# A change to a kernel

A Trainium2 kernel in Tile for eight cores. Each change is traced through the code before it is run; then its result is given, and at the end why.

## The inputs

From the reference program:

~~~python
D_MODEL = 1024
BATCH = 1
SEQ = 1024
DEPTH = 1
CHUNK = 64
MIX_WIDTH = D_MODEL
CONV_WIDTH = MIX_WIDTH // 2
RET_WIDTH = MIX_WIDTH - CONV_WIDTH
RET_HEADS = 4
RET_HEAD_DIM = RET_WIDTH // RET_HEADS
CONV_KERNEL = 31
D_FF = 4 * D_MODEL
ROPE_BASE = 10000.0
EPS = 1e-6
IN_WIDTH = 2 * CONV_WIDTH + 4 * RET_WIDTH
kernel_name = "hybrid_conv_retention_encoder"
_first_inputs = setup_float32
_narrow_inputs = setup_float32
_drawn_inputs = setup_float32
def setup_float32(seed: int = 0) -> dict:
    key = jax.random.key(0)
    ks = jax.random.split(key, 16)
    f32 = jnp.float32
    nrm = lambda k, shape, scale: jax.random.normal(k, shape, f32) * scale
    return {
        "x": nrm(ks[0], (BATCH, SEQ, D_MODEL), 1.0),
        "norm1_g": 1.0 + nrm(ks[1], (DEPTH, D_MODEL), 0.02),
        "w_in": nrm(ks[2], (DEPTH, D_MODEL, IN_WIDTH), D_MODEL ** -0.5),
        "conv_w": nrm(ks[3], (DEPTH, CONV_KERNEL, CONV_WIDTH), CONV_KERNEL ** -0.5),
        "conv_b": nrm(ks[4], (DEPTH, CONV_WIDTH), 0.02),
        "conv_ln_g": 1.0 + nrm(ks[5], (DEPTH, CONV_WIDTH), 0.02),
        "conv_ln_b": nrm(ks[6], (DEPTH, CONV_WIDTH), 0.02),
        "ret_norm_g": 1.0 + nrm(ks[7], (DEPTH, RET_WIDTH), 0.02),
        "w_out": nrm(ks[8], (DEPTH, MIX_WIDTH, D_MODEL), MIX_WIDTH ** -0.5),
        "norm2_g": 1.0 + nrm(ks[9], (DEPTH, D_MODEL), 0.02),
        "w_ff1": nrm(ks[10], (DEPTH, D_MODEL, D_FF), D_MODEL ** -0.5),
        "w_ff2": nrm(ks[11], (DEPTH, D_FF, D_MODEL), D_FF ** -0.5),
        "final_g": 1.0 + nrm(ks[12], (D_MODEL,), 0.02),
    }
def setup_float32(seed=0):
    import zlib
    import numpy as np
    out = dict(_first_inputs(seed))
    spreads = {}
    factors = {'norm1_g': 2.859,
     'conv_b': 15.958,
     'conv_ln_g': 46.488,
     'conv_ln_b': 52.475,
     'ret_norm_g': 20.415,
     'norm2_g': 10.484,
     'final_g': 8.263}
    for name, (base, spread) in spreads.items():
        noise = np.random.default_rng([zlib.crc32(name.encode()), seed]).standard_normal(out[name].shape)
        drawn = base * np.exp(spread * noise) if base else spread * noise
        out[name] = __import__('jax').numpy.asarray(drawn.astype(out[name].dtype))
    for name, factor in factors.items():
        out[name] = (out[name] * factor).astype(out[name].dtype)
    return out
def setup_float32(seed=0):
    out = dict(_narrow_inputs(seed))
    wider = {'conv_ln_g': 4.18, 'conv_ln_b': 3.82, 'ret_norm_g': 3.73, 'final_g': 3.23}
    for name, times in wider.items():
        mean = out[name].mean()
        out[name] = (mean + times * (out[name] - mean)).astype(out[name].dtype)
    return out
def setup_float32(seed=0):
    import zlib
    import numpy as np
    out = dict(_drawn_inputs(seed))
    spreads = {}
    factors = {}
    for name, (base, spread) in spreads.items():
        noise = np.random.default_rng([zlib.crc32(name.encode()), seed]).standard_normal(out[name].shape)
        drawn = base * np.exp(spread * noise) if base else spread * noise
        out[name] = __import__('jax').numpy.asarray(drawn.astype(out[name].dtype))
    for name, factor in factors.items():
        out[name] = (out[name] * factor).astype(out[name].dtype)
    return out
def setup_inputs():
    return {k: jnp.asarray(v).astype(jnp.bfloat16) for k, v in setup_float32(0).items()}
~~~

## The kernel

This version passes the check below. Lines that stand in the diff are not repeated here, as marked.

~~~python
import numpy as np
import ml_dtypes
import concourse.bass as bass
from concourse import mybir
from concourse.libnrt import (
    get_dma_mask_from_physical,
    logical_to_physical_core_id,
    PhysicalAddress,
)
BF = mybir.dt.bfloat16
F32 = mybir.dt.float32
ALU = mybir.AluOpType
ACTF = mybir.ActivationFunctionType
ENG = mybir.EngineType
EPS = 1e-6
S, D, H, HD = 1024, 1024, 4, 128
NT = 31
P = 128
FF_LOC = 2048
def input_shard_spec():
    return {
        "w_ff1": (None, None, "hbm"),
        "w_ff2": (None, "hbm", None),
    }
TA = 128 + 64 + 16 + 24 + 62
TB = 512 + 512 + 256
def _tables():
    pos = np.arange(S, dtype=np.float64)
    inv = 10000.0 ** (-np.arange(0, HD, 2, dtype=np.float64) / HD)
    ang = pos[:, None] * inv[None, :]
    lg = np.log(1.0 - np.exp2(-5.0 - np.arange(H, dtype=np.float64)))
    gq = np.exp(lg[None, :] * (pos[:, None] - 512.0))
    gk = np.exp(-lg[None, :] * (pos[:, None] - 512.0)) * HD ** -0.5
    j = np.arange(P)[:, None]
    i = np.arange(P)[None, :]
    ta = np.zeros((8, P, TA))
    tb = np.zeros((8, P, TB))
    for r in range(8):
        par = r % 2
        blocks = (r, r ^ 1)
        heads = (2 * par, 2 * par + 1)
        cs, sn = [], []
        for gt in (gk, gq):
            for b in blocks:
                rows = slice(b * P, (b + 1) * P)
                for h in heads:
                    cs.append(np.cos(ang[rows]) * gt[rows, h : h + 1])
                    sn.append(np.sin(ang[rows]) * gt[rows, h : h + 1])
        dm = []
        for h in heads:
            same = (j // 64) == (i // 64)
            dm.append(np.where(i >= j, 1.0, np.where(same, np.exp(2.0 * lg[h] * (j - i)), 0.0)))
        tb[r] = np.concatenate(cs + sn + dm, axis=1)
        mask = np.zeros((P, 16))
        for s in range(8):
            mask[:, s] = float(s % 2 == par and s // 2 < r // 2)
        mask[0:32, 8] = float(blocks[0] > 0)
        mask[32:64, 8] = float(blocks[1] > 0)
# ... lines 59 to 65 stand in the diff
        sel = np.zeros((P, 62))
        for a in range(2):
            for t in range(NT):
                sel[t * 4 + 2 * par + a, a * NT + t] = 0.5
        ta[r] = np.concatenate([np.eye(P), np.tile(np.eye(64), (2, 1)), mask, perm, sel], axis=1)
    f = ml_dtypes.bfloat16
    return ta.reshape(8 * P, TA).astype(f), tb.reshape(8 * P, TB).astype(f)
def _peer(arm, rank):
    base = arm.logical - arm.logical % 8
    phys = logical_to_physical_core_id(base + rank, arm.node_id_4, trn_type="TRN2")
    pa = PhysicalAddress.from_phys(phys % 128, node_id=arm.node_id_4)
    mask = get_dma_mask_from_physical(arm.pa.phys, pa.phys)
    return pa, mask
def kernel(tc, ins, outs):
    nc = tc.nc
    out = outs[0]
    V, A, G, T = nc.vector, nc.scalar, nc.gpsimd, nc.tensor
    MUL, ADD, SUB = ALU.mult, ALU.add, ALU.subtract
    groups = [list(range(8))]
    ta_np, tb_np = _tables()
    taba = nc.inline_tensor(ta_np, name="taba")
    tabb = nc.inline_tensor(tb_np, name="tabb")
    pid = nc.partition_id()
    par = pid % 2
    npar = (pid + 1) % 2
    row0 = pid * P
    prow0 = (pid // 2) * 256 + npar * P
    halo0 = ((pid + 7) % 8) * P + 96
    phalo0 = (((pid // 2) * 2 + npar + 7) % 8) * P + 96
    x = ins["x"]
    w_in = ins["w_in"][0]
    def gate(ins_, *after):
        for a in after:
            tc.add_manual_dep(
                ins_.ins,
                a.ins.name,
                mybir.DependencyInfo(mybir.DependencyClass.Sync, mybir.DependencyReason.DATA),
                reason="load after",
            )
    from contextlib import ExitStack
    with ExitStack() as es:
        es.enter_context(nc.allow_low_precision("bf16 matmul operands"))
        wp = es.enter_context(tc.tile_pool(name="wp", bufs=1))
        sp = es.enter_context(tc.tile_pool(name="sp", bufs=1))
        rp = es.enter_context(tc.tile_pool(name="rp", bufs=2))
        pm = es.enter_context(tc.tile_pool(name="pm", bufs=4, space=bass.MemoryType.PSUM))
        pt = es.enter_context(tc.tile_pool(name="pt", bufs=2, space=bass.MemoryType.PSUM))
        pc = es.enter_context(tc.tile_pool(name="pc", bufs=1, space=bass.MemoryType.PSUM))
        def bank(name):
            return pm.tile([P, 512], F32, name=name, tag="mm")
        def tbank(name):
            return pt.tile([P, 8, P], BF, name=name, tag="tp")
# ... lines 118 to 124 stand in the diff
        gat = S_([P, 8, D], "gat")
        es.enter_context(
            tc.manual_schedule(engines={ENG.PE, ENG.Activation, ENG.DVE, ENG.SP})
        )
        ca = S_([P, TA], "ca")
        cb = S_([P, TB], "cb")
# ... lines 131 to 137 stand in the diff
        wg = wp.tile([P, 8, 256], BF, name="wg")
        wag = wp.tile([P, 8, 2, 256], BF, name="wag", tag="wag")
        wo = wp.tile([P, 8, D], BF, name="wo")
        w1 = wp.tile([P, 8, FF_LOC], BF, name="w1")
        w2 = wp.tile([P, 16, D], BF, name="w2")
        ld = nc.sync.dma_start
        ld(out=xo[:, 0], in_=x[0, bass.ds(row0, P), :])
# ... lines 145 to 192 stand in the diff
            sems=7,
        ) as cc:
            s_state, s_c, s_r, s_h, s_f, s_g0, s_g1 = cc.sems
            def to_peer(dst, src, sem):
                for arm in tc.SwitchCoreId(engines=[ENG.Pool], n=128):
                    pa, mask = _peer(arm, (arm.logical % 8) ^ 1)
                    cc.remote_dma(dst, src, remote_sem=sem, pid=pa.pnc, routing_id=pa.rid, dma_engine_mask=mask)
                    cc.wait_inc(sem, mask.bit_count(), acquire=[dst])
            pwm = bank("pwm")
            for _ in range(7):
                T.matmul(pwm[:], zer[:, 0:P], zer[:], start=True, stop=True)
            tp1 = bank("tp1")
            T.matmul(tp1[:, 0:8], n1r[:], ident[0:8, 0:8], start=True, stop=True)
# ... lines 206 to 232 stand in the diff
                    w64[:, ct],
                    r64.unsqueeze(1).to_broadcast([P, NT, 64]),
                    wT[:, ct].unsqueeze(2).to_broadcast([P, NT, 64]),
                    MUL,
                )
            kq = S_([P, 8, P], "kq")
            rot = S_([P, 8, P], "rot")
            tA = S_([P, 8, P], "tA")
            tB = S_([P, 8, P], "tB")
            vb = S_([P, 4, P], "vb")
            def rotary(sl):
                q4 = kq[:, sl].rearrange("p h (t c) -> p h t c", t=2)
                a4 = tA[:, sl].rearrange("p h (t c) -> p h t c", t=2)
                b4 = tB[:, sl].rearrange("p h (t c) -> p h t c", t=2)
                o4 = rot[:, sl].rearrange("p h (t c) -> p h t c", t=2)
                c3, s3 = cosT[:, sl], sinT[:, sl]
                V.tensor_tensor(a4, q4, c3.unsqueeze(2).to_broadcast([P, 4, 2, 64]), MUL)
                V.tensor_tensor(b4[:, :, 0, :], q4[:, :, 1, :], s3, MUL)
                V.tensor_tensor(b4[:, :, 1, :], q4[:, :, 0, :], s3, MUL)
                V.tensor_tensor(o4[:, :, 0, :], a4[:, :, 0, :], b4[:, :, 0, :], SUB)
                V.tensor_tensor(o4[:, :, 1, :], a4[:, :, 1, :], b4[:, :, 1, :], ADD)
            def flat(ap):
                return ap.rearrange("p a c -> p (a c)")
            for b in range(2):
                pkv = bank("pkv")
                for k in range(8):
                    T.matmul(
                        pkv[:],
                        xg[:, k, b * 160 + 32 : b * 160 + 160],
                        wkv[:, k].rearrange("p t c -> p (t c)"),
# ... lines 263 to 285 stand in the diff
                    T.matmul(
                        pq[:, b * 256 : b * 256 + 256],
                        xg[:, k, b * 160 + 32 : b * 160 + 160],
                        wq[:, k, :],
                        start=k == 0,
# ... lines 291 to 297 stand in the diff
            for h in range(2):
                for b in range(2):
                    T.matmul(
                        pT[:, h * P : (h + 1) * P], rot[:, 2 * b + h, :], vb[:, 2 * b + h, :], start=b == 0, stop=b == 1
                    )
            for c in range(4):
                T.matmul(pS[:, c * P : (c + 1) * P], rot[:, c, :], vb[:, c, :], start=True, stop=True)
            st_mine = S_([P, 256], "st_mine")
            A.activation(st_mine[:], pT[:, 0:256], ACTF.Copy)
            inc_s = cc.remote_dma_broadcast_einops(
                sall[:], st_mine[:], remote_sem=s_state, repeat="R p f -> S p R f"
            )
            trig_s = cc.last_trigger
            cc.wait_inc(s_state, inc_s, acquire=[sall[:]])
            for a, base in ((2, 512), (3, 512), (0, 0), (1, 0)):
                off = (par if a % 2 == 0 else npar) * 256 + base
                d = ld(
                    out=wo[:, 2 * a : 2 * a + 2, :],
                    in_=ins["w_out"][0][bass.ds(off, 256), :].rearrange("(k p) c -> p k c", p=P),
                )
                gate(d, trig_s)
            w1s = ins["w_ff1"][0].rearrange("(k p) c -> p k c", p=P)
            w2s = ins["w_ff2"][0].rearrange("(k p) c -> p k c", p=P)
            for f in range(2):
                ld(out=w1[:, :, f * 512 : (f + 1) * 512], in_=w1s[:, :, f * 512 : (f + 1) * 512])
            mI = S_([P, 8, P], "mI")
            G.tensor_tensor(
                mI[:], ident.unsqueeze(1).to_broadcast([P, 8, P]), msk[:, 0:8].unsqueeze(2).to_broadcast([P, 8, P]), MUL
            )
# ... lines 327 to 343 stand in the diff
            qkT = S_([P, 8, P], "qkT")
            for ct in range(2):
                pag = [bank("pga"), bank("pgb")]
                for half in (1, 0):
                    for k in range(8):
                        T.matmul(
                            pag[half][:, 0:320],
                            wag[:, k, half, ct * P : (ct + 1) * P],
                            xg[:, k, :],
                            start=k == 0,
                            stop=k == 7,
                        )
# ... lines 356 to 368 stand in the diff
            for c in range(4):
                T.matmul(psc[:, c * P : (c + 1) * P], qkT[:, c, :], qkT[:, 4 + c, :], start=True, stop=True)
            sm = S_([P, 4, P], "sm")
            V.tensor_tensor(
                sm[:].rearrange("p (b h) c -> p b (h c)", b=2),
                psc[:].rearrange("p (b h c) -> p b (h c)", b=2, c=P),
                flat(dm).unsqueeze(1).to_broadcast([P, 2, 256]),
# ... lines 376 to 385 stand in the diff
                    for i in range(2):
                        jj = t % 2
                        last = T.matmul(
                            pcv[i][64 * jj : 64 * jj + 64, ct, :],
                            w64[64 * i : 64 * i + 64, ct, t, :],
                            h3[64 * i : 64 * i + 64, :, 2 + t : 2 + t + P],
                            start=t < 2,
                            stop=t >= NT - 2,
# ... lines 394 to 408 stand in the diff
                for k in range(8):
                    T.matmul(
                        pg[:, b * 256 : b * 256 + 256],
                        xg[:, k, b * 160 + 32 : b * 160 + 160],
                        wg[:, k, :],
                        start=k == 0,
# ... lines 415 to 421 stand in the diff
                hs = slice(c * P, (c + 1) * P)
                T.matmul(po[:, hs], sm[:, c, :], vb[:, c, :], start=True, stop=False)
# ... lines 424 to 463 stand in the diff
                    for a in range(len(kk)):
                        T.matmul(
                            pw[n][:],
                            src[:, a, :],
                            wo[:, kk[a], n * 512 : (n + 1) * 512],
# ... lines 469 to 508 stand in the diff
            th2 = tbank("th2")
            hT2 = S_([P, 8, P], "hT2")
            for n in range(2):
                ns = slice(n * 512, (n + 1) * 512)
# ... lines 513 to 524 stand in the diff
                d = ld(out=w2[:, 4 * f : 4 * f + 4], in_=w2s[:, 4 * f : 4 * f + 4])
                gate(d, ht_i)
            ld(out=fg[:], in_=ins["final_g"][:].unsqueeze(0).to_broadcast([P, D]))
            for n in range(2):
                ns = slice(n * 512, (n + 1) * 512)
                V.tensor_tensor(x2[:, ns], pw[n][:], xo[:, 0, ns], ADD)
            ss2 = S_([P, 1], "ss2", F32)
            r2 = S_([P, 1], "r2", F32)
            hid = wp.tile([P, 2, 16, P], BF, name="hid", tag="wkv")
            hidv = hid[:].rearrange("p b f c -> p f b c")
            src = (hT2, hpar)
            def relu2(dst, pf):
                rl = rp.tile([P, 512], BF, name="rl")
                A.activation(rl[:], pf[:], ACTF.Relu)
                return rl
            for b in range(2):
                pf = bank("pf")
                for f in range(4):
                    for k in range(8):
                        T.matmul(
                            pf[:, f * P : (f + 1) * P],
                            w1[:, k, f * P : (f + 1) * P],
                            src[b][:, k, :],
                            start=k == 0,
                            stop=k == 7,
                        )
                rl = rp.tile([P, 512], BF, name="rl")
                A.activation(rl[:], pf[:], ACTF.Relu)
                V.tensor_tensor(hid[:, b, 0:4, :].rearrange("p f c -> p (f c)"), rl[:], rl[:], MUL)
                if b == 0:
                    A.activation(junk[:], x2[:], ACTF.Square, scale=1.0 / 32, accum_out=ss2[:])
                    V.tensor_scalar(r2[:], ss2[:], EPS, None, ADD)
                    V.reciprocal(r2[:], r2[:])
            for f in range(4, 16):
                for b in range(2):
                    if f % 4 == 0 and b == 0:
                        pfs = [bank("pf"), bank("pf")]
                    for k in range(8):
                        T.matmul(
                            pfs[b][:, (f % 4) * P : (f % 4 + 1) * P],
                            w1[:, k, f * P : (f + 1) * P],
                            src[b][:, k, :],
                            start=k == 0,
                            stop=k == 7,
                        )
                if f % 4 == 3:
                    for b in range(2):
                        rl = rp.tile([P, 512], BF, name="rl")
                        A.activation(rl[:], pfs[b][:], ACTF.Relu)
                        V.tensor_tensor(
                            hid[:, b, f - 3 : f + 1, :].rearrange("p f c -> p (f c)"), rl[:], rl[:], MUL
                        )
            fsend = S_([P, D], "fsend", tag="mI")
            for n in range(2):
                pp = bank("pp")
                for f in range(16):
                    T.matmul(pp[:], hid[:, 1, f, :], w2[:, f, n * 512 : (n + 1) * 512], start=f == 0, stop=f == 15)
                A.activation(fsend[:, n * 512 : (n + 1) * 512], pp[:], ACTF.Copy)
# ... lines 583 to 601 stand in the diff
            for arm in tc.SwitchCoreId(engines=[ENG.Pool], n=128):
                r = arm.logical % 8
                pa, mask = _peer(arm, 0)
                tot = 0
                if r == 0:
                    base = arm.logical - arm.logical % 8
                    for o in range(8):
                        srcp = logical_to_physical_core_id(base + o, arm.node_id_4, trn_type="TRN2")
                        tot += get_dma_mask_from_physical(srcp % 128, arm.pa.phys).bit_count()
                for n in range(2):
                    cc.remote_dma(
                        gat[:, r, n * 512 : (n + 1) * 512],
                        fin[n][:],
                        remote_sem=(s_g0, s_g1)[n],
                        pid=pa.pnc,
                        routing_id=pa.rid,
                        dma_engine_mask=mask,
                    )
                if r == 0:
                    for n in range(2):
                        cc.wait_inc((s_g0, s_g1)[n], tot, acquire=[gat[:, :, n * 512 : (n + 1) * 512]])
            for n in range(2):
                ld(
                    out=out[0].rearrange("(r p) c -> p r c", p=P)[:, :, n * 512 : (n + 1) * 512],
                    in_=gat[:, :, n * 512 : (n + 1) * 512],
                )
~~~

## The check

Each version is built for the chip and then run in the instruction-level simulator with its race detector on. The run must end, and the outputs must be finite and agree with the reference within bounds. A version can fail by a data race, a semaphore race, a deadlock, NaN or inf, wrong values, a read of memory that it has not written, or a refusal by the build. The simulator fills memory that was never written with NaN and refuses most reads of bytes that still belong to an earlier tile. Tile gives a tile its slot at its first write; tiles of one tag take their slots in the order in which the code first writes them, while other ready work may be reordered; a deadlock over slots is found when the kernel is built. The race detector takes semaphore waits and drains, with what follows from them, as order. Queue order serves between TensorE's matmuls and transposes, except in the row-tile case below; on another engine it does not order a compute instruction's write after an earlier compute instruction's read, whatever the distance. It also counts as data races, when nothing orders them, two engines on one PSUM bank and 32-partition quadrant, reads included; two matmuls from different row tiles of one tiling mode into one bank and quadrant; and two Pool instructions in which different Q7 cores both read or both write the same 16 partitions, the cores being counted from each operand's start partition. A wait on an engine's compute instruction covers its earlier compute instructions. Most reads of SBUF or PSUM bytes last written under another tensor's name are refused, padding included.

## Change 1, to the kernel above

~~~diff
--- before.py
+++ after.py
@@ -59,7 +59,7 @@
         mask[:, 9] = par
         mask[:, 10] = 1 - par
         own = [2 * par, 2 * par + 1, 2 - 2 * par, 3 - 2 * par]
-        order = list(range(8)) + [8 + g * 4 + o for g in range(4) for o in own]
+        order = list(range(8)) + [8 + g * 4 + o for g in range(3) for o in own]
         perm = np.zeros((P, 24))
         for c, o in enumerate(order):
             perm[o, c] = 1.0
@@ -118,7 +118,7 @@
         def S_(shape, name, dt=BF, tag=None):
             return sp.tile(shape, dt, name=name, tag=tag or name)
         sall = S_([P, 8, 256], "sall")
-        crecv = S_([P, 2, P], "crecv")
+        crecv = S_([P, 256], "crecv")
         rrecv = S_([P, 2, P], "rrecv")
         hpar = S_([P, 8, P], "hpar")
         fpar = S_([P, D], "fpar")
@@ -131,7 +131,8 @@
         xo = S_([P, 2, D], "xo")
         xh = S_([64, D], "xh")
         n1r = S_([8, P], "n1r")
-        prow = S_([24, P], "prow")
+        prow = S_([20, P], "prow")
+        cbr = S_([1, 256], "cbr")
         cwr = S_([124, P], "cwr")
         wkv = wp.tile([P, 8, 2, 256], BF, name="wkv", tag="wkv")
         wq = wp.tile([P, 8, 256], BF, name="wq")
@@ -145,48 +146,48 @@
         nc.scalar.dma_start(out=ca[:], in_=taba[bass.ds(row0, P), :])
         nc.scalar.dma_start(out=n1r[:], in_=ins["norm1_g"].rearrange("o (a c) -> (o a) c", c=P))
         ld(out=xo[:, 1], in_=x[0, bass.ds(prow0, P), :])
-        nc.scalar.dma_start(out=cwr[:], in_=ins["conv_w"].rearrange("o t (a c) -> (o t a) c", c=P))
         wkv_src = w_in[:, 1536:2560].rearrange("(k p) (t c) -> p k t c", p=P, c=512)
-        for hf in range(2):
+        def wkv_load(hf):
             for t in range(2):
                 ld(out=wkv[:, 4 * hf : 4 * hf + 4, t], in_=wkv_src[:, 4 * hf : 4 * hf + 4, t, bass.ds(par * 256, 256)])
+        wkv_load(0)
+        ld(out=cwr[:], in_=ins["conv_w"].rearrange("o t (a c) -> (o t a) c", c=P))
+        wkv_load(1)
         ld(out=xh[0:32], in_=x[0, bass.ds(halo0, 32), :])
         ld(out=xh[32:64], in_=x[0, bass.ds(phalo0, 32), :])
         ld(out=cb[:], in_=tabb[bass.ds(row0, P), :])
         ld(out=wq[:], in_=w_in[:, 1024:1536].rearrange("(k p) c -> p k c", p=P)[:, :, bass.ds(par * 256, 256)])
         wag_src = w_in[:, 0:1024].rearrange("(k p) (t c) -> p k t c", p=P, c=512)
-        for t in range(2):
+        for t in (1, 0):
             ld(out=wag[:, :, t], in_=wag_src[:, :, t, bass.ds(par * 256, 256)])
-        for k, (nm, n) in enumerate(
-            [("norm2_g", 8), ("conv_b", 4), ("conv_ln_g", 4), ("conv_ln_b", 4), ("ret_norm_g", 4)]
-        ):
-            o = [0, 8, 12, 16, 20][k]
+        ld(out=wg[:], in_=w_in[:, 2560:3072].rearrange("(k p) c -> p k c", p=P)[:, :, bass.ds(par * 256, 256)])
+        for k, (nm, n) in enumerate([("norm2_g", 8), ("conv_ln_g", 4), ("conv_ln_b", 4), ("ret_norm_g", 4)]):
+            o = [0, 8, 12, 16][k]
             ld(out=prow[o : o + n, :], in_=ins[nm].rearrange("o (a c) -> (o a) c", c=P))
-        ld(out=wg[:], in_=w_in[:, 2560:3072].rearrange("(k p) c -> p k c", p=P)[:, :, bass.ds(par * 256, 256)])
+        ld(out=cbr[:], in_=ins["conv_b"][:, bass.ds(par * 256, 256)])
         cosT = cb[:, 0:512].rearrange("p (h c) -> p h c", c=64)
         sinT = cb[:, 512:1024].rearrange("p (h c) -> p h c", c=64)
         dm = cb[:, 1024:1280].rearrange("p (h c) -> p h c", c=P)
         ident = ca[:, 0:128]
         r64 = ca[:, 128:192]
         msk = ca[:, 192:208]
-        perm = ca[0:24, 208:232]
+        perm = ca[0:20, 208:228]
         selw = ca[0:124, 232:294]
         warm = S_([P, 1], "warm", F32)
         V.memset(warm[:], 0.0)
         A.activation(warm[:], warm[:], ACTF.Silu)
         zer = S_([P, 512], "zer")
         V.memset(zer[:], 0.0)
-        onec = S_([P, 1], "onec")
-        V.memset(onec[:], 1.0 / 512)
-        onesf = S_([P, P], "onesf", F32)
-        V.memset(onesf[:], 1.0)
+        ones1 = S_([1, P], "ones1")
+        V.memset(ones1[:], 1.0)
         mh = S_([P, 4], "mh", F32)
         V.memset(mh[:], -0.5)
-        V.memset(gat[:], 0.0)
+        V.memset(gat[:, 0:4], 0.0)
+        G.memset(gat[:, 4:8], 0.0)
         def rsq(dst, src, n=1):
-            p = dst.shape[0]
-            G.tensor_scalar(dst, src, EPS, None, ADD)
-            G.tensor_tensor(dst, dst, mh[0:p, 0:n], ALU.pow)
+            G.scalar_tensor_tensor(dst, src, EPS, mh[0 : dst.shape[0], 0:n], ADD, ALU.pow)
+        def sumsq(junk, src, scale, acc):
+            V.scalar_tensor_tensor(junk, src, scale, src, MUL, MUL, accum_out=acc)
         with tc.collective(
             replica_groups=groups,
             shared_outs=[sall[:], crecv[:], rrecv[:], hpar[:], fpar[:], gat[:]],
@@ -206,27 +207,40 @@
             g1 = S_([P, 8], "g1", F32)
             V.tensor_copy(g1[:], tp1[:, 0:8])
             xg = S_([P, 8, 320], "xg")
-            tx0 = tbank("tx0")
-            for k in range(8):
-                T.transpose(tx0[:, k, :], xo[:, 0, k * P : (k + 1) * P], ident)
-            for q in range(2):
-                ks = slice(4 * q, 4 * q + 4)
-                V.tensor_tensor(xg[:, ks, 32:160], tx0[:, ks, :], g1[:, ks].unsqueeze(2).to_broadcast([P, 4, P]), MUL)
+            xg4 = xg[:].rearrange("p k (b c) -> p k b c", b=2)
+            xs = S_([P, 2, D], "xs")
             ss1 = S_([P, 2], "ss1", F32)
+            r1 = S_([P, 2], "r1", F32)
             junk = S_([P, D], "junk")
+            junkv = S_([P, D], "junkv")
             A.activation(junk[:], xo[:, 0], ACTF.Square, scale=1.0 / 32, accum_out=ss1[:, 0:1])
-            T.matmul(tp1[:, 64:126], cwr[:], selw, start=True, stop=True)
+            rsq(r1[:, 0:1], ss1[:, 0:1])
+            sumsq(junkv[:], xo[:, 1], 1.0 / D, ss1[:, 1:2])
+            rsq(r1[:, 1:2], ss1[:, 1:2])
+            for b in range(2):
+                V.tensor_scalar(xs[:, b], xo[:, b], r1[:, b : b + 1], None, MUL)
+                tx = tbank("tx")
+                for k in range(8):
+                    T.transpose(tx[:, k, :], xs[:, b, k * P : (k + 1) * P], ident)
+                for q in range(2):
+                    ks = slice(4 * q, 4 * q + 4)
+                    if b and q:
+                        for k in range(4, 8):
+                            A.activation(xg4[:, k, b, 32:160], tx[:, k, :], ACTF.Copy, scale=g1[:, k : k + 1])
+                    else:
+                        V.tensor_tensor(
+                            xg4[:, ks, b, 32:160], tx[:, ks, :], g1[:, ks].unsqueeze(2).to_broadcast([P, 4, P]), MUL
+                        )
             mskf = S_([P, 16], "mskf", F32)
             V.tensor_copy(mskf[:], msk)
+            T.matmul(tp1[:, 64:126], cwr[:], selw, start=True, stop=True)
             wT = S_([P, 2, NT], "wT")
             V.tensor_copy(wT[:].rearrange("p a t -> p (a t)"), tp1[:, 64:126])
-            tx1 = tbank("tx1")
-            for k in range(8):
-                T.transpose(tx1[:, k, :], xo[:, 1, k * P : (k + 1) * P], ident)
-            V.tensor_tensor(xg[:, :, 192:320], tx1[:], g1[:].unsqueeze(2).to_broadcast([P, 8, P]), MUL)
-            A.activation(junk[:], xo[:, 1], ACTF.Square, scale=1.0 / 32, accum_out=ss1[:, 1:2])
-            r1 = S_([P, 2], "r1", F32)
-            rsq(r1[:], ss1[:], 2)
+            ssh = S_([64, 1], "ssh", F32)
+            A.activation(junk[0:64, :], xh[:], ACTF.Square, scale=1.0 / 32, accum_out=ssh[:])
+            rh = S_([64, 1], "rh", F32)
+            rsq(rh[:], ssh[:])
+            G.tensor_tensor(rh[:], rh[:], mskf[0:64, 8:9], MUL)
             w64 = S_([P, 2, NT, 64], "w64")
             for ct in range(2):
                 G.tensor_tensor(
@@ -263,23 +277,20 @@
                         start=k == 0,
                         stop=k == 7,
                     )
-                A.activation(flat(kq[:, 2 * b : 2 * b + 2]), pkv[:, 0:256], ACTF.Copy, scale=r1[:, b : b + 1])
-                V.tensor_scalar(flat(vb[:, 2 * b : 2 * b + 2]), pkv[:, 256:512], r1[:, b : b + 1], None, MUL)
+                A.activation(flat(kq[:, 2 * b : 2 * b + 2]), pkv[:, 0:256], ACTF.Copy)
+                V.tensor_copy(flat(vb[:, 2 * b : 2 * b + 2]), pkv[:, 256:512])
             rotary(slice(0, 4))
+            xhs = S_([64, D], "xhs")
+            V.tensor_scalar(xhs[:], xh[:], rh[:], None, MUL)
             th = tbank("th")
             for k in range(8):
-                T.transpose(th[:, k, 0:64], xh[:, k * P : (k + 1) * P], ident[0:64, 0:64])
+                T.transpose(th[:, k, 0:64], xhs[:, k * P : (k + 1) * P], ident[0:64, 0:64])
             V.tensor_tensor(
-                xg[:].rearrange("p k (b c) -> p k b c", b=2)[:, :, :, 0:32],
+                xg4[:, :, :, 0:32],
                 th[:, :, 0:64].rearrange("p k (b c) -> p k b c", b=2),
                 g1[:].unsqueeze(2).unsqueeze(3).to_broadcast([P, 8, 2, 32]),
                 MUL,
             )
-            ssh = S_([64, 1], "ssh", F32)
-            A.activation(junk[0:64, :], xh[:], ACTF.Square, scale=1.0 / 32, accum_out=ssh[:])
-            rh = S_([64, 1], "rh", F32)
-            rsq(rh[:], ssh[:])
-            G.tensor_tensor(rh[:], rh[:], mskf[0:64, 8:9], MUL)
             pq = bank("pq")
             for b in range(2):
                 for k in range(8):
@@ -291,7 +302,7 @@
                         stop=k == 7,
                     )
                 A.activation(
-                    flat(kq[:, 4 + 2 * b : 6 + 2 * b]), pq[:, b * 256 : b * 256 + 256], ACTF.Copy, scale=r1[:, b : b + 1]
+                    flat(kq[:, 4 + 2 * b : 6 + 2 * b]), pq[:, b * 256 : b * 256 + 256], ACTF.Copy
                 )
             pS = bank("pS")
             pT = bank("pT")
@@ -327,17 +338,6 @@
             rotary(slice(4, 8))
             sS = S_([P, 512], "sS")
             A.activation(sS[:], pS[:], ACTF.Copy)
-            dg = S_([P, 2, P], "dg", F32)
-            dgh = S_([64, 64], "dgh", F32)
-            for b in range(2):
-                V.tensor_scalar(dg[:, b], ident, r1[:, b : b + 1], None, MUL)
-            V.tensor_scalar(dgh[:], ident[0:64, 0:64], rh[:], None, MUL)
-            pr = bank("pr")
-            pr3 = pr[:, 0:320].rearrange("p (b c) -> p b c", b=2)
-            T.matmul(pr3[:, :, 32:160], onesf[:], dg[:], start=True, stop=True)
-            T.matmul(pr3[:, :, 0:32], onesf[0:64, :], dgh[:].rearrange("p (b c) -> p b c", b=2), start=True, stop=True)
-            rbc = S_([P, 320], "rbc", F32)
-            A.activation(rbc[:], pr[:, 0:320], ACTF.Copy)
             hT = S_([P, 2, 320], "hT")
             pcv = [pc.tile([P, 2, 256], F32, name=f"pcv{i}") for i in range(2)]
             tqk = tbank("tqk")
@@ -356,13 +356,9 @@
                 if ct == 0:
                     for h in range(8):
                         T.transpose(tqk[:, h, :], rot[:, h, :], ident)
-                gg = rp.tile([P, 320], BF, name="gg")
-                aa = rp.tile([P, 320], BF, name="aa")
                 tg = rp.tile([P, 320], BF, name="tg")
-                V.tensor_tensor(gg[:], pag[1][:, 0:320], rbc[:], MUL)
-                A.activation(tg[:], gg[:], ACTF.Tanh, scale=0.5)
-                V.tensor_tensor(aa[:], pag[0][:, 0:320], rbc[:], MUL)
-                V.scalar_tensor_tensor(hT[:, ct, :], tg[:], 1.0, aa[:], ADD, MUL)
+                A.activation(tg[:], pag[1][:, 0:320], ACTF.Tanh, scale=0.5)
+                V.scalar_tensor_tensor(hT[:, ct, :], tg[:], 1.0, pag[0][:, 0:320], ADD, MUL)
                 if ct == 0:
                     A.activation(flat(qkT[:]), flat(tqk[:]), ACTF.Copy)
             psc = bank("psc")
@@ -376,10 +372,10 @@
                 MUL,
             )
             tpar = bank("tpar")
-            T.matmul(tpar[:, 0:24], prow[:], perm, start=True, stop=True)
-            parc = S_([P, 24], "parc", F32)
-            V.tensor_copy(parc[:], tpar[:, 0:24])
-            g2, cb_, lng, lnb, rg = (parc[:, a:b] for a, b in ((0, 8), (8, 12), (12, 16), (16, 20), (20, 24)))
+            T.matmul(tpar[:, 0:20], prow[:], perm, start=True, stop=True)
+            parc = S_([P, 20], "parc", F32)
+            V.tensor_copy(parc[:], tpar[:, 0:20])
+            g2, lng, lnb, rg = (parc[:, a:b] for a, b in ((0, 8), (8, 12), (12, 16), (16, 20)))
             def taps(ct):
                 h3 = hT[:, ct].rearrange("p (b c) -> p b c", b=2)
                 for t in range(NT):
@@ -394,15 +390,6 @@
                             skip_group_check=True,
                         )
                 return last
-            taps(0)
-            pst0 = bank("pst0")
-            for r in range(8):
-                T.matmul(pst0[:, 0:256], mI[:, r, :], sall[:, r, :], start=r == 0, stop=r == 7)
-            st0 = S_([P, 2, 256], "st0")
-            for b in range(2):
-                V.scalar_tensor_tensor(
-                    st0[:, b], sS[:, 256 - b * 256 : 512 - b * 256], mskf[:, 9 + b : 10 + b], pst0[:, 0:256], MUL, ADD
-                )
             pg = bank("pg")
             gs = S_([P, 4, P], "gs")
             for b in range(2):
@@ -415,7 +402,15 @@
                         stop=k == 7,
                     )
                 A.activation(
-                    flat(gs[:, 2 * b : 2 * b + 2]), pg[:, b * 256 : b * 256 + 256], ACTF.Silu, scale=r1[:, b : b + 1]
+                    flat(gs[:, 2 * b : 2 * b + 2]), pg[:, b * 256 : b * 256 + 256], ACTF.Silu
+                )
+            pst0 = bank("pst0")
+            for r in range(8):
+                T.matmul(pst0[:, 0:256], mI[:, r, :], sall[:, r, :], start=r == 0, stop=r == 7)
+            st0 = S_([P, 2, 256], "st0")
+            for b in range(2):
+                V.scalar_tensor_tensor(
+                    st0[:, b], sS[:, 256 - b * 256 : 512 - b * 256], mskf[:, 9 + b : 10 + b], pst0[:, 0:256], MUL, ADD
                 )
             po = bank("po")
             for c in (2, 3, 0, 1):
@@ -424,40 +419,58 @@
                 T.matmul(po[:, hs], qkT[:, 4 + c, :], st0[:, c // 2, (c % 2) * P : (c % 2 + 1) * P], start=False, stop=True)
             sso = S_([P, 4], "sso", F32)
             for c in range(4):
-                A.activation(
-                    junk[:, 0:P], po[:, c * P : (c + 1) * P], ACTF.Square, scale=HD ** -0.5, accum_out=sso[:, c : c + 1]
-                )
+                pc_ = po[:, c * P : (c + 1) * P]
+                if c % 2:
+                    A.activation(junk[:, 0:P], pc_, ACTF.Square, scale=HD ** -0.5, accum_out=sso[:, c : c + 1])
+                else:
+                    V.scalar_tensor_tensor(junkv[:, 0:P], pc_, 1.0 / HD, pc_, MUL, MUL, accum_out=sso[:, c : c + 1])
             ro = S_([P, 4], "ro", F32)
             rsq(ro[:], sso[:], 4)
-            last_tap = taps(1)
+            taps(0)
             yr = S_([P, 4, P], "yr")
             for c in (2, 3, 0, 1):
                 V.scalar_tensor_tensor(yr[:, c, :], po[:, c * P : (c + 1) * P], ro[:, c : c + 1], gs[:, c, :], MUL, MUL)
             ty = tbank("ty")
             for c in (2, 3, 0, 1):
                 T.transpose(ty[:, c, :], yr[:, c, :], ident)
+            rsend = S_([P, 2, P], "rsend")
+            rown = S_([P, 2, P], "rown")
+            V.tensor_tensor(rsend[:], ty[:, 2:4, :], rg[:, 0:2].unsqueeze(2).to_broadcast([P, 2, P]), MUL)
+            to_peer(rrecv[:], rsend[:], s_r)
+            V.tensor_tensor(rown[:], ty[:, 0:2, :], rg[:, 0:2].unsqueeze(2).to_broadcast([P, 2, P]), MUL)
+            pcs = bank("pcs")
+            T.matmul(
+                pcs[:].rearrange("p (b c) -> p b c", b=2),
+                ones1[:],
+                cbr[:].unsqueeze(1).to_broadcast([1, 2, 256]),
+                start=True,
+                stop=False,
+                skip_group_check=True,
+            )
             cpar = S_([P, 2, 512], "cpar")
             A.activation(cpar[:, 0, :], pcv[0][:].rearrange("p a c -> p (a c)"), ACTF.Copy)
-            V.tensor_copy(cpar[:, 1, :], pcv[1][:].rearrange("p a c -> p (a c)"))
-            pcs = bank("pcs")
-            for i in range(2):
-                T.matmul(pcs[64 * i : 64 * i + 64, :], r64, cpar[:, i, :], start=True, stop=True, skip_group_check=True)
-            pcs4 = pcs[:].rearrange("p (a b c) -> p a b c", a=2, b=2)
-            csend = S_([P, 2, P], "csend")
-            cown = S_([P, 2, P], "cown")
-            A.activation(csend[:, 0], pcs4[:, 0, 1], ACTF.Identity, bias=cb_[:, 0:1])
-            V.tensor_scalar(csend[:, 1], pcs4[:, 1, 1], cb_[:, 1:2], None, ADD)
-            to_peer(crecv[:], csend[:], s_c)
-            A.activation(cown[:, 0], pcs4[:, 0, 0], ACTF.Identity, bias=cb_[:, 0:1])
-            V.tensor_scalar(cown[:, 1], pcs4[:, 1, 0], cb_[:, 1:2], None, ADD)
-            rsend = S_([P, 2, P], "rsend")
-            rown = S_([P, 2, P], "rown")
-            rs_i = V.tensor_tensor(rsend[:], ty[:, 2:4, :], rg[:, 0:2].unsqueeze(2).to_broadcast([P, 2, P]), MUL)
-            to_peer(rrecv[:], rsend[:], s_r)
+            cp_i = V.tensor_copy(cpar[:, 1, :], pcv[1][:].rearrange("p a c -> p (a c)"))
             for f in range(2, 4):
                 d = ld(out=w1[:, :, f * 512 : (f + 1) * 512], in_=w1s[:, :, f * 512 : (f + 1) * 512])
-                gate(d, rs_i)
-            V.tensor_tensor(rown[:], ty[:, 0:2, :], rg[:, 0:2].unsqueeze(2).to_broadcast([P, 2, P]), MUL)
+                gate(d, cp_i)
+            for b in (1, 0):
+                for ct in range(2):
+                    for i in range(2):
+                        o = b * 256 + ct * P + i * 64
+                        T.matmul(
+                            pcs[:, o : o + 64],
+                            cpar[:, i, ct * 256 + b * P : ct * 256 + b * P + P],
+                            r64,
+                            start=False,
+                            stop=True,
+                            skip_group_check=True,
+                        )
+            csend = S_([P, 256], "csend")
+            A.activation(csend[:], pcs[:, 256:512], ACTF.Copy)
+            to_peer(crecv[:], csend[:], s_c)
+            bst = S_([P, 2, 6], "bst", F32)
+            mv = S_([P, 2], "mv", F32)
+            V.bn_stats(bst[:, 0], pcs[:, 0:256])
             pw = [bank("pw0"), bank("pw1")]
             def wout(src, kk, start, stop):
                 for n in range(2):
@@ -469,40 +482,22 @@
                             start=start and a == 0,
                             stop=stop and a == len(kk) - 1,
                         )
-            csq = S_([P, 4, P], "csq")
-            V.tensor_tensor(csq[:, 0:2], cown[:], cown[:], MUL)
             wout(rown, (4, 5), True, False)
-            pst = bank("pst")
-            V.tensor_tensor(csq[:, 2:4], crecv[:], crecv[:], MUL)
-            for q in range(2):
-                for ct in range(4):
-                    src = csq[:, ct, :] if q else (cown[:, ct, :] if ct < 2 else crecv[:, ct - 2, :])
-                    T.matmul(pst[:, q : q + 1], src, onec[:], start=ct == 0, stop=ct == 3)
             wout(rrecv, (6, 7), False, False)
-            mom = S_([P, 4], "mom", F32)
-            V.tensor_copy(mom[:, 0:2], pst[:, 0:2])
-            V.tensor_tensor(mom[:, 2:3], mom[:, 0:1], mom[:, 0:1], MUL)
-            V.tensor_tensor(mom[:, 3:4], mom[:, 1:2], mom[:, 2:3], SUB)
-            V.tensor_scalar(mom[:, 3:4], mom[:, 3:4], 0.0, None, ALU.max)
+            V.bn_stats(bst[:, 1], crecv[:])
+            V.bn_aggr(mv[:], bst[:].rearrange("p a c -> p (a c)"))
             lrs = S_([P, 1], "lrs", F32)
-            rsq(lrs[:], mom[:, 3:4])
-            dl = S_([P, 2, P], "dl", F32)
-            V.tensor_scalar(dl[:, 0, :], ident, lrs[:], None, MUL)
-            V.tensor_scalar(dl[:, 1, :], dl[:, 0, :], mom[:, 0:1], None, MUL)
-            pl = bank("pl")
-            T.matmul(pl[:, 0:256], onesf[:], flat(dl[:]), start=True, stop=True)
-            zc = S_([P, 4, P], "zc", F32)
-            zb = S_([P, 4, P], "zb")
+            rsq(lrs[:], mv[:, 1:2])
+            zc = S_([P, 4, P], "zc")
+            V.tensor_scalar(flat(zc[:, 0:2]), pcs[:, 0:256], mv[:, 0:1], lrs[:], SUB, MUL)
+            V.tensor_scalar(flat(zc[:, 2:4]), crecv[:], mv[:, 0:1], lrs[:], SUB, MUL)
+            tz = tbank("tz")
             yTc = S_([P, 4, P], "yTc")
-            for hf in range(2):
-                hs = slice(2 * hf, 2 * hf + 2)
-                src = crecv if hf else cown
-                V.tensor_tensor(zc[:, hs], src[:], pl[:, 0:P].unsqueeze(1).to_broadcast([P, 2, P]), MUL)
-                V.tensor_tensor(zb[:, hs], zc[:, hs], pl[:, P : 2 * P].unsqueeze(1).to_broadcast([P, 2, P]), SUB)
-                for ct in range(2 * hf, 2 * hf + 2):
-                    A.activation(
-                        yTc[:, ct, :], zb[:, ct, :], ACTF.Silu, scale=lng[:, ct : ct + 1], bias=lnb[:, ct : ct + 1]
-                    )
+            for ct in range(4):
+                T.transpose(tz[:, ct, :], zc[:, ct, :], ident)
+                A.activation(
+                    yTc[:, ct, :], tz[:, ct, :], ACTF.Silu, scale=lng[:, ct : ct + 1], bias=lnb[:, ct : ct + 1]
+                )
             wout(yTc, (0, 1, 2, 3), False, True)
             x2b = S_([P, D], "x2b", tag="tA")
             x2 = S_([P, D], "x2", F32)
@@ -513,12 +508,16 @@
                 V.tensor_tensor(x2b[:, ns], pw[n][:], xo[:, 0, ns], ADD)
                 for k in range(4 * n, 4 * n + 4):
                     T.transpose(th2[:, k, :], x2b[:, k * P : (k + 1) * P], ident)
+            for n in range(2):
+                nv = 4 if n == 0 else 2
                 ht_i = V.tensor_tensor(
-                    hT2[:, 4 * n : 4 * n + 4, :],
-                    th2[:, 4 * n : 4 * n + 4, :],
-                    g2[:, 4 * n : 4 * n + 4].unsqueeze(2).to_broadcast([P, 4, P]),
+                    hT2[:, 4 * n : 4 * n + nv, :],
+                    th2[:, 4 * n : 4 * n + nv, :],
+                    g2[:, 4 * n : 4 * n + nv].unsqueeze(2).to_broadcast([P, nv, P]),
                     MUL,
                 )
+            for k in (6, 7):
+                A.activation(hT2[:, k, :], th2[:, k, :], ACTF.Copy, scale=g2[:, k : k + 1])
             to_peer(hpar[:], hT2[:], s_h)
             fg = S_([P, D], "fg")
             for f in range(4):
@@ -583,19 +582,20 @@
             to_peer(fpar[:], fsend[:], s_f)
             yp = wp.tile([P, 2, D], F32, name="yp", tag="wag")
             y, pre = yp[:, 0], yp[:, 1]
-            ss3 = S_([P, 2], "ss3", F32)
+            ss3 = S_([P, 3], "ss3", F32)
             V.scalar_tensor_tensor(pre, fpar[:], r2[:], x2[:], MUL, ADD)
-            for n in range(2):
-                ns = slice(n * 512, (n + 1) * 512)
+            for c, (n0, nn) in enumerate(((0, 512), (512, 256), (768, 256))):
+                ns = slice(n0, n0 + nn)
                 pp = bank("pp")
                 for f in range(16):
-                    T.matmul(pp[:], hid[:, 0, f, :], w2[:, f, ns], start=f == 0, stop=f == 15)
-                V.scalar_tensor_tensor(y[:, ns], pp[:], r2[:], pre[:, ns], MUL, ADD)
-                A.activation(junk[:, ns], y[:, ns], ACTF.Square, scale=1.0 / 32, accum_out=ss3[:, n : n + 1])
+                    T.matmul(pp[:, 0:nn], hid[:, 0, f, :], w2[:, f, ns], start=f == 0, stop=f == 15)
+                V.scalar_tensor_tensor(y[:, ns], pp[:, 0:nn], r2[:], pre[:, ns], MUL, ADD)
+                A.activation(junk[:, ns], y[:, ns], ACTF.Square, scale=1.0 / 32, accum_out=ss3[:, c : c + 1])
                 V.tensor_tensor(y[:, ns], y[:, ns], fg[:, ns], MUL)
+            e3 = S_([P, 1], "e3", F32)
             r3 = S_([P, 1], "r3", F32)
-            G.tensor_tensor(r3[:], ss3[:, 0:1], ss3[:, 1:2], ADD)
-            rsq(r3[:], r3[:])
+            G.scalar_tensor_tensor(e3[:], ss3[:, 0:1], EPS, ss3[:, 1:2], ADD, ADD)
+            G.scalar_tensor_tensor(r3[:], ss3[:, 2:3], e3[:], mh[:, 0:1], ADD, ALU.pow)
             fin = [S_([P, 512], f"fin{n}", tag=("zer", "sm")[n]) for n in range(2)]
             V.tensor_scalar(fin[0][:], y[:, 0:512], r3[:], None, MUL)
             A.activation(fin[1][:], y[:, 512:1024], ACTF.Copy, scale=r3[:])
~~~

### Trace

1. The hunks in order.
 - `order` covers 3 groups of parameter rows instead of 4, so 20 entries.
 - `crecv` becomes [P, 256]. `prow` shrinks to 20 rows and `cbr` [1, 256] is new.
 - Loads are reordered. `cwr` moves to SP, `conv_b` goes to `cbr`, and `perm` is `ca[0:20, 208:228]`.
 - `onec` and `onesf` go and `ones1` comes. The `gat` memset is split between V and G. `rsq` becomes one Pool instruction, and `sumsq` is new.
 - `x` is normalised into `xs` before the transposes (`tx` replaces `tx0` and `tx1`). The halo is scaled into `xhs`, and the `r1` scales leave `kq`, `vb` and `gs`.
 - `dg`, `dgh`, `pr`, `rbc`, `gg` and `aa` go. The tanh gate reads `pag` directly.
 - `parc` has 20 columns.
 - The `taps(0)` call after `def taps` goes, and `pg` and `pst0` swap places. Two of the four `sso` sums move to V.
 - Where `last_tap = taps(1)` stood, `taps(0)` stands. `pcs` becomes token-major with the bias as a K=1 matmul, and the sends change order.
 - The layer norm uses `bn_stats` and `bn_aggr`, then transposes into `tz`.
 - `hT2` is split between V and A. The last product runs in three column pieces, and `r3` comes from `e3`.

2. Tables. `order` has 8 + 3·4 = 20 entries, while `perm` in `_tables` keeps 24 columns, so TA stays 294. `ca[0:20, 208:228]` selects 20 rows and 20 columns of it. `prow` is filled at rows 0:8, 8:12, 12:16 and 16:20, and the slices of `parc` are (0,8), (8,12), (12,16), (16,20). These agree.

3. Does `cbr` carry the right channels? Before, `own` put blocks `2*par` and `2*par+1` first, i.e. channels par·256 to par·256+255. `conv_b[:, bass.ds(par * 256, 256)]` is the same range. In `pcs` the column is b·256 + ct·128 + i·64, so the channel is ct·128 + i·64 + c, which fits. Closed.

4. Normalised inputs. `r1[:, 0:1]` is written by Pool before `xs[:, 0]` reads it, and `r1[:, 1:2]` before `xs[:, 1]`. `tx` fills `xg4[:, :, b, 32:160]`: V takes all of b=0 and k 0..3 of b=1, A takes k 4..7 of b=1. The halo columns 0:32 of both halves come from `th`, from `xhs` scaled by the masked `rh`. All 320 columns of `xg` are written. The Pool operands (`mh[0:64]`, `rh`, `mskf[0:64, 8:9]`) start at partition 0, so each Q7 core meets only its own 16 partitions.

5. Banks. With four slots in tag "mm", first writes run pwm, tp1, pkv, pkv, pq, pS, pT, then pgb, pga twice, psc, tpar, pg, pst0, po, pcs, pw0, pw1. The evacuation of each tile stands before the fourth following first write; `sS` reads `pS` before the gate matmuls. No cycle over slots appears. Removed tiles (`gg`, `aa`, `dg`, `rbc`, `dl`, `csq`, `zb`, `onesf`) are about as large as the added ones (`xs`, `junkv`, `xhs`, `cbr`), so space does not grow materially.

6. New operand on V: `V.scalar_tensor_tensor(junkv[:, 0:P], pc_, 1.0 / HD, pc_, MUL, MUL, accum_out=...)` with `pc_ = po[:, c * P : (c + 1) * P]`. Both tensor inputs are PSUM. The Trainium skill, on PSUM, says that a VectorE instruction may take one tensor input from PSUM, and that with two the second is read as zeros without an error. For c = 0 and 2 `sso` would then be 0 and `ro` would be (1e-6)^-0.5 = 1000. That is a fault in values on the chip. Whether the simulator or the build models it is not shown. `sumsq` on `xo` has both inputs in SBUF and is not affected.

7. The convolution accumulators. `pcv` is two tiles [P, 2, 256] F32 from pool `pc`, one bank each, from `bufs=1` and two names. The only writer is in `taps(ct)`: `pcv[i][64 * jj : 64 * jj + 64, ct, :]`. Is it called for both values of ct?
 - Old calls: `taps(0)` after the definition and `last_tap = taps(1)` after `rsq(ro[:], sso[:], 4)`.
 - New: the first is deleted by `-            taps(0)`, the second by `-            last_tap = taps(1)`; the one added line is `+            taps(0)`.
 - The hunk `@@ -424,40 +419,58 @@` announces 58 new lines. Counted from the `T.matmul(po[:, hs], qkT...` context to `for n in range(2)` of `wout`, it prints 58, so no call is hidden in it.
 - The parts printed in the kernel hold no other call, and the omitted line ranges are all covered by the diff.
 So `taps` runs with ct=0 only.

8. By hand for ct=0: t=0 writes partitions 0:64 of columns `[0, 0:256]` of `pcv[0]` and `pcv[1]` with start; t=1 does partitions 64:128; t=15 accumulates on 64:128; t=29 and t=30 stop each half. Columns `[1, 0:256]` of both tiles are written by nothing. A start matmul clears written bits over the bank on the 32-partition quadrants it writes but, by the Trainium skill's PSUM page, leaves the data of other bytes alone, so it does not count as a write of them.

9. Who reads them? `A.activation(cpar[:, 0, :], pcv[0][:].rearrange("p a c -> p (a c)"), ACTF.Copy)` reads all 512 columns, and `V.tensor_copy(cpar[:, 1, :], pcv[1][:]...)` does the same. Columns 256:512 were never written. Could an earlier tile have left data there? Pool `pc` holds only the two `pcv` tiles, so nothing else writes those banks. The read is of unwritten PSUM, NaN in the simulator.

10. Does it spread? The `pcs` matmuls with ct=1 take `cpar[:, i, 256 + b * P : ...]` as stationary operand, so if nothing refused the read, `pcs` columns 128:256 and 384:512 would be NaN, then `csend`, `bn_stats` and the output. The read does not depend on any schedule.

11. Remaining places. The K=1 bias matmul opens `pcs` over 512 columns with start, and the 16 following matmuls with start=False add to it. ACT's `csend` and V's `bn_stats` both read the `pcs` bank, and Tile serialises two engines on one bank of a tensor. `bst` is written at 0 and 1 before `bn_aggr`. `zc` and `tz` cover ct 0..3. `hT2` is covered: 0:4, 4:6, then k = 6 and 7. `ss3` columns 0, 1 and 2 are all written before `e3` and `r3`. `s_r` and `s_c` keep one send and one wait each, in the same order on both peers.

12. Weighing. Certain on every schedule: the copies into `cpar` read half of each `pcv` bank, which no instruction writes, because `taps(1)` is no longer called. The two-PSUM operand of step 6 would at most give wrong finite numbers, unless a build rule refuses it earlier. The forecast is a failure by a read of never-written PSUM at the `cpar` copies, with NaN as what it would carry on.

Verdict before the run: it reads memory that it has not written, or goes out of bounds (chance of passing: 3 in 100).

### Result

The version was refused by the build.

~~~text
ValueError: I-196: Engine Pool is invalid for TensorScalarPtr instruction. Must be DVE. A scalar_tensor_tensor runs only on the Vector engine (DVE), and the compiler refuses the program. Use nc.vector.scalar_tensor_tensor
~~~

## Trying a fix

Message I-196 says that `scalar_tensor_tensor` runs only on DVE and was given to Pool. The change did this three times: the new body of `rsq`, and the lines for `e3` and `r3`. Here each is to become instructions Pool takes. The old pair, `G.tensor_scalar` and `G.tensor_tensor` with `ALU.pow`, is known to build, so `rsq` returns to it. The three sums of `ss3` go through two Pool adds and `rsq`, which adds EPS once. Moving them to V would put `pow` on an engine where the kernel never used it. Two faults stand behind this refusal: step 7, no call of `taps(1)`, and step 6, a V instruction with `po` as both inputs. `taps(1)` returns, and V squares an SBUF copy.

~~~diff
--- before.py
+++ after.py
@@ -186,5 +186,6 @@
         G.memset(gat[:, 4:8], 0.0)
         def rsq(dst, src, n=1):
-            G.scalar_tensor_tensor(dst, src, EPS, mh[0 : dst.shape[0], 0:n], ADD, ALU.pow)
+            G.tensor_scalar(dst, src, EPS, None, ADD)
+            G.tensor_tensor(dst, dst, mh[0 : dst.shape[0], 0:n], ALU.pow)
         def sumsq(junk, src, scale, acc):
             V.scalar_tensor_tensor(junk, src, scale, src, MUL, MUL, accum_out=acc)
@@ -424,5 +425,6 @@
                     A.activation(junk[:, 0:P], pc_, ACTF.Square, scale=HD ** -0.5, accum_out=sso[:, c : c + 1])
                 else:
-                    V.scalar_tensor_tensor(junkv[:, 0:P], pc_, 1.0 / HD, pc_, MUL, MUL, accum_out=sso[:, c : c + 1])
+                    V.tensor_copy(junkv[:, P : 2 * P], pc_)
+                    sumsq(junkv[:, 0:P], junkv[:, P : 2 * P], 1.0 / HD, sso[:, c : c + 1])
             ro = S_([P, 4], "ro", F32)
             rsq(ro[:], sso[:], 4)
@@ -434,4 +436,5 @@
             for c in (2, 3, 0, 1):
                 T.transpose(ty[:, c, :], yr[:, c, :], ident)
+            taps(1)
             rsend = S_([P, 2, P], "rsend")
             rown = S_([P, 2, P], "rown")
@@ -595,6 +598,7 @@
             e3 = S_([P, 1], "e3", F32)
             r3 = S_([P, 1], "r3", F32)
-            G.scalar_tensor_tensor(e3[:], ss3[:, 0:1], EPS, ss3[:, 1:2], ADD, ADD)
-            G.scalar_tensor_tensor(r3[:], ss3[:, 2:3], e3[:], mh[:, 0:1], ADD, ALU.pow)
+            G.tensor_tensor(e3[:], ss3[:, 0:1], ss3[:, 1:2], ADD)
+            G.tensor_tensor(e3[:], e3[:], ss3[:, 2:3], ADD)
+            rsq(r3[:], e3[:])
             fin = [S_([P, 512], f"fin{n}", tag=("zer", "sm")[n]) for n in range(2)]
             V.tensor_scalar(fin[0][:], y[:, 0:512], r3[:], None, MUL)
~~~

No Pool `scalar_tensor_tensor` remains, and both halves of each `pcv` bank are written before the `cpar` copies. The starts of `taps(1)` clear bits of ct=0 only after its sums are complete. The bf16 copy of `po` rounds single terms of a sum of 128 squares, which is small. What may still be hidden is a build rule on the K=1 matmul, on `bn_stats` or on `accum_out`, or SBUF space. No new tile is added, so passing is more likely than not. Chance of passing: 72 in 100.

The patched version passed the check.

With no `scalar_tensor_tensor` left on Pool the build went through, which agrees with the message; the three lines were replaced together, so the run does not tell them apart. The patched version was not run on a chip. The patch cures the fault and gives up the one-instruction `rsq` and `r3`. The `taps(1)` and `sso` hunks were not tested alone. "Moving them to V would put `pow` on an engine" is false of `e3`: its line has only `ADD, ADD`, so it could move to V.

## Why change 1 failed

The deciding rule, that the build takes this fused operation on the Vector engine alone, comes from the message. The message does not say which of the three lines was met; likely it is the one inside `rsq`, called early as `rsq(r1[:, 0:1], ss1[:, 0:1])`. Before the change the two Pool instructions of `rsq`, and the plain `G.tensor_tensor` that formed `r3`, kept these lines within what the build takes.

On a chip. The build refuses this version, so no program exists and nothing reaches a chip.

The trace in hindsight. Step 4 fell short: its statements hold, but it left out the deciding point. It visited the Pool work of `rsq`, but judged only partitions and never asked whether Pool may run `G.scalar_tensor_tensor`. Step 11 passed over `e3` and `r3` likewise, checking only that `ss3` was written. Step 11 also miscounts: the loops over `b`, `ct` and `i` issue 8 matmuls into `pcs` after the bias matmul, not 16. Step 5 lists `pS` before `pT`, although the printed matmuls write `pT` first. Neither slip bears on the refusal.

The replaced lines showed the contrast: `G.tensor_scalar` and `G.tensor_tensor` had passed, and every `scalar_tensor_tensor` in the passing kernel's printed lines is on `V`. That marks the engine as new for this operation, though it does not state the rule.

Step 12 ranked the `cpar` read first without settling the engine legality that a build checks before any run. Steps 7 to 9 stand from the code: only `taps(0)` is called, so half of each `pcv` tile is never written; that failure was not run. Step 6, two PSUM inputs on V, rests on the skill page and was not run either. The patched version has neither fault.

To carry over. When a fusion replaces two Pool instructions by one, check that the fused operation is allowed on Pool: the build takes `scalar_tensor_tensor` on the Vector engine only. A build refusal comes before any fault that needs a run.
